# A change to a kernel

A Trainium2 kernel in raw Bass. Each change is traced through the code before it is run; then its result is given, and at the end why.

## The inputs

From the reference program:

~~~python
D_MODEL = 1024
BATCH = 1
SEQ = 256
DEPTH = 2
N_MIXERS = 2
A_HEADS = 8
A_HEAD_DIM = D_MODEL // A_HEADS
MOBA_BLOCK = 256
MOBA_TOPK = 3
MOBA_QCHUNK = 64
R_HEADS = 4
R_QK_DIM = D_MODEL // R_HEADS
R_V_DIM = 2 * D_MODEL // R_HEADS
R_CHUNK = 128
D_FF = 4 * D_MODEL
ROPE_THETA = 10000.0
EPS = 1e-6
NEG = -1e30
N_A = (DEPTH + 1) // 2
N_R = DEPTH // 2
kernel_name = "moba_retention_hybrid_trunk"
_drawn_inputs = setup_inputs
def setup_inputs(seed: int = 0) -> dict:
    key = jax.random.key(seed)
    ks = jax.random.split(key, 12)
    f32 = jnp.float32
    D = D_MODEL
    return {
        "x": jax.random.normal(ks[0], (BATCH, SEQ, D), f32),
        "norm_mix_g": 1.0 + 0.05 * jax.random.normal(ks[1], (DEPTH, D), f32),
        "norm_mlp_g": 1.0 + 0.05 * jax.random.normal(ks[2], (DEPTH, D), f32),
        "a_w_qkv": jax.random.normal(ks[3], (N_A, D, 3 * D), f32) * D ** -0.5,
        "a_q_gain": 1.0 + 0.05 * jax.random.normal(ks[4], (N_A, A_HEAD_DIM), f32),
        "a_k_gain": 1.0 + 0.05 * jax.random.normal(ks[5], (N_A, A_HEAD_DIM), f32),
        "a_w_o": jax.random.normal(ks[6], (N_A, D, D), f32) * D ** -0.5,
        "r_w_in": jax.random.normal(ks[7], (N_R, D, 6 * D), f32) * D ** -0.5,
        "r_w_out": jax.random.normal(ks[8], (N_R, 2 * D, D), f32) * (2 * D) ** -0.5,
        "mlp_w1": jax.random.normal(ks[9], (DEPTH, D, D_FF), f32) * D ** -0.5,
        "mlp_w2": jax.random.normal(ks[10], (DEPTH, D_FF, D), f32) * D_FF ** -0.5,
    }
def setup_inputs(seed=0):
    import zlib
    import numpy as np
    out = dict(_drawn_inputs(seed))
    spreads = {}
    factors = {'a_q_gain': 4.726, 'a_k_gain': 4.112}
    for name, (base, spread) in spreads.items():
        noise = np.random.default_rng([zlib.crc32(name.encode()), seed]).standard_normal(out[name].shape)
        drawn = base * np.exp(spread * noise) if base else spread * noise
        out[name] = __import__('jax').numpy.asarray(drawn.astype(out[name].dtype))
    for name, factor in factors.items():
        out[name] = (out[name] * factor).astype(out[name].dtype)
    return out
~~~

## The kernel

This version passes the check below. Parts that the changes do not touch are left out, as marked.

~~~python
from contextlib import ExitStack, contextmanager
import numpy as np
import concourse.bass as bass
from concourse import mybir
F32 = mybir.dt.float32
F32R = mybir.dt.float32r
BF16 = mybir.dt.bfloat16
ACT = mybir.ActivationFunctionType
ALU = mybir.AluOpType
AX = mybir.AxisListType.X
P = 128
SEQ = 256
D = 1024
FF = 4096
TT = SEQ // P
# ... lines 16 to 18 left out
HR = 4
DK = D // HR
DV = 2 * D // HR
THETA = 10000.0
EPS = 1e-6
NEG = -1e30
RING = 4
AHEAD = RING - 1
CH = 2048
# ... lines 28 to 48 left out
BANK_O = [3, 0]
GAIN = [0, 2, 1, 3]
WO_ORDER = [(0, 0), (1, 0), (0, 1), (1, 1)]
WOUT_ORDER = [(0, 0), (0, 1), (0, 2), (1, 0), (1, 1), (1, 2), (0, 3), (1, 3)]
QKV_ORDER = [0, 2, 1, 3, 4, 5]
SLOTS = 4 * 6 + 4
def attention_schedule():
    at = [[] for _ in range(SLOTS)]
    for k in range(0, SLOTS, 2):
        at[k].append(("split", k // 2 + AHEAD))
    for b in range(4):
# ... lines 60 to 66 stand in the diff
    for h in range(HA):
        at[S_AT[h]] += [("S", h), ("E", h)]
        at[S_AT[h] + 1].append(("N", h))
        at[P_AT[h]].append(("P", h))
# ... lines 71 to 77 stand in the diff
    return at
S_AT = [14, 14, 16, 18, 20, 21, 23, 24]
P_AT = [16, 17, 18, 20, 23, 24, 25, 26]
A_AT = [21, 22, 22, 23, 25, 26, 27, 27]
O_AT = [21, 22, 22, 23, 26, 27, None, None]
SCHEDULE = attention_schedule()
class Ticks:
    def __init__(self, sem):
        self.sem, self.n, self.shift = sem, 0, 0
    def mark(self, instruction):
        instruction.then_inc(self.sem, 1)
        self.n += 1
        return self.n + self.shift
    def now(self):
        return self.n + self.shift
def program(nc, x_in, tables, norm_mix_g, norm_mlp_g, a_w_qkv, a_q_gain, a_k_gain, a_w_o, r_w_in,
            r_w_out, mlp_w1, mlp_w2, out):
    rope_a, rope_r, decay, causal, ident_in = tables
    with ExitStack() as ctx:
        def sb(name, shape, dt=F32):
            return ctx.enter_context(nc.sbuf_tensor(name, shape, dt))
        def sem(name):
            return ctx.enter_context(nc.semaphore(name))
        raw = sb("raw", [P, RING, CH])
        hi = sb("hi", [P, RING, CH], F32R)
        lo = sb("lo", [P, RING, CH], F32R)
        x = sb("x", [P, TT, D])
        h_both = sb("h_both", [P, KD, 2, SEQ], F32R)
        hT_hi, hT_lo = h_both[:, :, 0, :], h_both[:, :, 1, :]
        stage_a = sb("stage_a", [P, 2, 512])
        stage_b = sb("stage_b", [P, 2, 512])
        decay_sb = sb("decay_sb", [P, HR, 384])
        pT = nc.alloc_sbuf_tensor_at("pT", [P, 4, 384], F32, offset=nc.sbuf_base - HR * 384 * 4)
# ... lines 111 to 116 stand in the diff
        ssq = sb("ssq", [P, TT, 2])
        nrm = sb("nrm", [P, 8, TT])
        half = sb("half", [P, 8])
        small = sb("small", [P, 64])
        sb("arena", [P, 2 * KF * SEQ])
        arena_at = nc.sbuf_base - 2 * KF * SEQ * 4
        def at(name, offset, shape, dt=F32):
            return nc.alloc_sbuf_tensor_at(name, shape, dt, offset=arena_at + offset)
        KB = 1024
        aT_hi = at("aT_hi", 0, [P, KF, SEQ], F32R)
        aT_lo = at("aT_lo", 32 * KB, [P, KF, SEQ], F32R)
        qkT = at("qkT", 0, [P, 2, HA, SEQ])
# ... lines 129 to 135 stand in the diff
        gains = at("gains", 63 * KB, [P, 2, P])
        rope_g = at("rope_g", 55 * KB, [P, 2, TT, 2, P])
        mask = at("mask", 59 * KB, [P, 384])
# ... lines 139 to 145 stand in the diff
        scr = ctx.enter_context(nc.psum_tensor("scr", [P, 4, 512], F32))
        raw_ready = [sem(f"raw_ready{s}") for s in range(RING)]
        ident_in_sem = sem("ident_in")
        gains_in = sem("gains_in")
        gainsT_ready = sem("gainsT_ready")
        gcol_ready = sem("gcol_ready")
        tables_in = sem("tables_in")
        tables_r_in = sem("tables_r_in")
# ... lines 154 to 156 left out
        used = sem("used")
        tok0_ready = sem("tok0_ready")
        acc_free = sem("acc_free")
        x_ready = sem("x_ready")
        xT_ready = sem("xT_ready")
        hT_hi_ready = sem("hT_hi_ready")
        hT_ready = sem("hT_ready")
        ssq_ready = sem("ssq_ready")
        dv = Ticks(sem("dve_step"))
        pl = Ticks(sem("pool_step"))
        cross_ready = sem("cross_ready")
        sq_ready = sem("sq_ready")
        aT_hi_ready = sem("aT_hi_ready")
# ... lines 170 to 179 stand in the diff
        s_ready = sem("s_ready")
        m_ready = sem("m_ready")
        e_ready = sem("e_ready")
        p_ready = sem("p_ready")
        pTp_ready = sem("pTp_ready")
        pT_ready = sem("pT_ready")
        o_ready = sem("o_ready")
        oT_hi_ready = sem("oT_hi_ready")
        oT_ready = sem("oT_ready")
        t_ready = sem("t_ready")
        qk_r_ready = sem("qk_r_ready")
        k_cur_ready = sem("k_cur_ready")
        v_r_ready = sem("v_r_ready")
# ... lines 193 to 198 stand in the diff
        zTp_ready = sem("zTp_ready")
        zT_hi_ready = sem("zT_hi_ready")
        zT_ready = sem("zT_ready")
        out_done = sem("out_done")
        def token_chunks(w):
            return w.rearrange("(kg kt p) (n c) -> n kg p kt c", kt=4, p=P, c=NC)
        def feature_chunks(w):
            return w.rearrange("(kt p) (m c) -> m p kt c", p=P, c=MC)
# ... lines 207 to 216 left out
        def _(sp):
            def load(g, s, view, src):
                sp.wait_ge(lo_ready, 4 * g + (s + 1))
                sp.dma_start(view(raw, s), src).then_inc(raw_ready[s], 16)
            def load_w1(layer):
                with sp.Fori(0, 4) as i:
                    for s in range(RING):
# ... lines 224 to 242 left out
            with sp.Fori(0, 2) as i:
                for s in range(RING):
                    load(i + C_QK // 4, s, feat_view, qk_w[i * 4 + s])
            with sp.Fori(0, HR) as h:
                for s in range(RING):
# ... lines 248 to 253 left out
            for n in range(2):
                for t in range(TT):
# ... lines 256 to 260 left out
        def _(pool):
            pool.sem_inc(qk_r_ready, 4)
            pool.dma_start(rope_t[:], rope_a).then_inc(tables_in, 16)
            for i, g in enumerate((a_q_gain, a_k_gain)):
                pool.dma_start(gains[:, i, :], g.broadcast_to([P, P])).then_inc(tables_in, 16)
            pool.dma_start(mask[:], causal).then_inc(tables_in, 16)
            pool.dma_start(rope_r_sb[:], rope_r).then_inc(tables_r_in, 16)
            half_set = pl.mark(nc.gpsimd.memset(half[:], -0.5))
            pool.wait_ge(pl.sem, half_set)
            pool.wait_ge(tables_in, 16 * 4)
            for i in range(2):
                for t in range(TT):
                    for part in range(2):
                        pl.mark(nc.gpsimd.tensor_tensor(rope_g[:, i, t, part, :], rope_t[:, t, part, :],
                                                        gains[:, i, :], ALU.mult))
            npow = 0
            def power(dst, src, n):
                nonlocal npow
                npow += 1
                pool.wait_ge(var_ready, npow)
                nc.gpsimd.tensor_tensor(dst, src, half[:, 0:n], ALU.pow).then_inc(pow_ready, 1)
            def norm_power():
# ... lines 283 to 303 stand in the diff
                norm_power()
            mlp(0)
            norm_power()
            with pool.Fori(0, 2) as i:
                for s in range(4):
                    pool.wait_ge(t_ready, i * 4 + (s + 1))
                    a = stage_a[:, s % 2, :].rearrange("p (two t) -> p two t", two=2)
                    b = stage_b[:, s % 2, :].rearrange("p (two t) -> p two t", two=2)
                    for o in range(2):
                        nc.gpsimd.tensor_tensor(qk_r[:, bass.ds(i * 4 + s, 1), o, :], a[:, o:o + 1, :],
                                                b[:, 1 - o:2 - o, :], ALU.add).then_inc(qk_r_ready, 1)
            for h in range(HR):
                power(small[:, 20:22], small[:, 18:20], TT)
            mlp(1)
        @block.tensor
        def _(pe):
            pe.sem_inc(used, RING)
            def chunk_in(g, s):
                pe.wait_ge(lo_ready, 4 * g + (s + 1 + RING))
            def three(dst, a_hi, a_lo, b_hi, b_lo, first, last):
                nc.tensor.matmul(dst, a_hi, b_hi, start=first, stop=False)
                nc.tensor.matmul(dst, a_hi, b_lo, start=False, stop=False)
                return nc.tensor.matmul(dst, a_lo, b_hi, start=False, stop=last)
            def token_chunk(c_g, s, first, last, k0, bank0, slot, lhs, after=lambda t: None):
                chunk_in(c_g, s)
                for t in range(TT):
                    if first:
                        pe.wait_ge(acc_free, bank0 + (t + 1))
                    for kt in range(4):
                        k = k0 + kt
                        m = three(acc[:, slot + t, :],
# ... lines 335 to 337 left out
                    if t == 0 and last:
                        m.then_inc(tok0_ready, 1)
                    if t == 1:
                        m.then_inc(used, 1)
                    after(t)
            def token_form(g0, s0, n_chunks, bank0, slot, lhs, before=lambda kg: None,
                           between=lambda kg: None):
                for kg in range(n_chunks):
                    before(kg)
                    token_chunk(g0 + (s0 + kg) // RING, (s0 + kg) % RING, kg == 0,
                                kg == n_chunks - 1, 4 * kg, bank0, slot, lhs)
                    between(kg)
            def feature_form(g, s, bank0, hT_need=None):
                chunk_in(g, s)
                pe.wait_ge(acc_free, bank0 + 1)
                for o in range(2):
                    for kt in range(KD):
                        if hT_need is not None and o == 0:
                            pe.wait_ge(hT_ready, hT_need + kt + 1)
                        m = three(acc[:, s, o * SEQ:(o + 1) * SEQ],
# ... lines 358 to 360 left out
                m.then_inc(used, 1)
            def wide_feature_form(g, s, bank0, hT_need=None):
                chunk_in(g, s)
                pe.wait_ge(acc_free, bank0 + 2)
                for o in range(2):
                    bank = acc[:, 2 * (s % 2) + o, :]
                    for kt in range(KD):
                        if hT_need is not None and o == 0:
                            pe.wait_ge(hT_ready, hT_need + kt + 1)
                        nc.tensor.matmul(bank, feat_view(hi, s)[:, kt, o * P:(o + 1) * P],
                                         h_both[:, kt, :, :].rearrange("p b t -> p (b t)"),
                                         start=kt == 0, stop=False)
                        m = nc.tensor.matmul(bank[:, 0:SEQ], feat_view(lo, s)[:, kt, o * P:(o + 1) * P],
                                             hT_hi[:, kt, :], start=False, stop=kt == KD - 1)
                m.then_inc(used, 1)
            def transpose_x(norm, kts):
                for t in range(TT):
                    for kt in kts:
# ... lines 379 to 382 left out
                        m = nc.tensor.transpose(scr[:, kt % 4, t * P:(t + 1) * P],
# ... lines 384 to 386 left out
            def early_x(norm):
                return lambda kg: transpose_x(norm, range(4)) if kg == 0 else None
            hT = (hT_hi, hT_lo)
            pe.wait_ge(ident_in_sem, 16)
            pe.wait_ge(gains_in, 32)
            nc.tensor.transpose(acc[:, 0, 0:4 * KD], gain_rows[:],
                                ident[0:4 * KD, 0:4 * KD]).then_inc(gainsT_ready, 1)
            for n in range(2):
# ... lines 395 to 401 stand in the diff
                    m = nc.tensor.transpose(scr[:, 0, h * P:(h + 1) * P],
                                            rot[:, p_i % 2, h * P:(h + 1) * P], ident[:])
                m.then_inc(rotT_ready, 1)
            def scores(h):
                pe.wait_ge(qkT_ready, 4 + 4 * (h // 4))
                if h >= 1:
                    pe.wait_ge(m_ready, h)
                nc.tensor.matmul(scr[:, 2, 0:P], qkT[:, 0, h, 0:P], qkT[:, 1, h, 0:P],
                                 start=True, stop=True)
                nc.tensor.matmul(scr[:, 2, P:384], qkT[:, 0, h, P:SEQ], qkT[:, 1, h, :],
                                 start=True, stop=True).then_inc(s_ready, 1)
            def transpose_p(h):
# ... lines 414 to 416 left out
                b = scr[:, 1, :]
# ... lines 418 to 421 left out
            def attend(h):
# ... lines 423 to 428 left out
                bank = scr[:, BANK_O[h % 2], :]
                nc.tensor.matmul(bank[:, 0:SEQ], v_att[:, 0, h * P:(h + 1) * P], pT[:, h % 4, 0:SEQ],
                                 start=True, stop=False)
                nc.tensor.matmul(bank[:, P:SEQ], v_att[:, 1, h * P:(h + 1) * P],
                                 pT[:, h % 4, SEQ:384], start=False, stop=True).then_inc(o_ready, 1)
            def behind(k):
                for what, i in SCHEDULE[k]:
                    if what == "T":
                        transpose_rot(i)
                    elif what == "S":
                        scores(i)
                    elif what == "P":
                        transpose_p(i)
                    elif what == "A":
# ... lines 443 to 475 left out
            def z_transposes(h, t):
                pe.wait_ge(z_ready, h * 2 + (t + 1))
                pe.wait_ge(zT_ready, h * 2 + (t + 1))
                for a in range(4):
                    m = nc.tensor.transpose(scr[:, 3, a * P:(a + 1) * P],
                                            sg[:, t, a * P:(a + 1) * P], ident[:])
                m.then_inc(zTp_ready, 1)
            def head(h, first):
                token_form(h + C_VG // 4, 0, 2, h * 4 + B_VG, 0, hT)
                pe.wait_ge(k_cur_ready, h + 1)
                if not first:
                    pe.wait_ge(sT_ready, h)
                for half_d in range(2):
                    nc.tensor.matmul(scr[:, 0, 0:SEQ], k_cur[:, half_d, 0:P],
                                     qk_r[:, bass.ds(h, 1), half_d, :].rearrange("p a t -> p (a t)"),
                                     start=half_d == 0, stop=half_d == 1)
                for half_d in range(2):
                    m = nc.tensor.matmul(scr[:, 0, SEQ:384], k_cur[:, half_d, P:SEQ],
                                         qk_r[:, bass.ds(h, 1), half_d, P:SEQ].rearrange("p a t -> p (a t)"),
                                         start=half_d == 0, stop=half_d == 1)
                m.then_inc(sr_ready, 1)
                if not first:
                    z_transposes(h - 1, 0)
                token_form(h + C_VG // 4, 2, 2, h * 4 + (B_VG + 2), 2, hT,
# ... lines 500 to 510 stand in the diff
            for c, (n, kg) in enumerate(WOUT_ORDER):
                pe.wait_ge(zT_ready, 1 + 2 * (kg + 1))
                token_chunk(C_WOUT // 4 + c // 4, c % 4, kg == 0, kg == 3, 4 * kg, B_WOUT + 2 * n,
                            2 * n, (zT_hi, zT_lo),
                            after=lambda t: z_transposes(HR - 1, c - 1) if c in (1, 2) and t == 1 else
                            transpose_x(3, range(4)) if c == 7 and t == 0 else None)
            transpose_x(3, range(4, KD))
            mlp(1, 3)
        @block.scalar
        def _(act):
            def split(g, s):
                act.wait_ge(raw_ready[s], g * 16 + 16)
                act.wait_ge(used, 4 * g + (s + 1))
                nc.scalar.activation(hi[:, s, :], raw[:, s, :], ACT.Copy).then_inc(hi_ready, 1)
            def split_ahead(g, s):
                split(g + (s + AHEAD) // RING, (s + AHEAD) % RING)
            def norm_hi(norm, kts):
                for kt in kts:
                    act.wait_ge(xT_ready, 8 * norm + kt + 1)
                    nc.scalar.activation(hT_hi[:, kt, :], scr[:, kt % 4, 0:SEQ], ACT.Copy,
                                         scale=gcol[:, GAIN[norm], kt:kt + 1]).then_inc(hT_hi_ready, 1)
            def norm_squares(norm):
                for t in range(TT):
                    for n in range(2):
                        if norm + t + n > 0:
                            act.wait_ge(ssq_ready, 4 * norm + 2 * t + n)
                        nc.scalar.activation(junk[:], x[:, t, n * NC:(n + 1) * NC], ACT.Square,
                                             accum_out=ssq[:, t, n:n + 1]).then_inc(ssq_ready, 1)
            act.dma_start(ident[:], ident_in).then_inc(ident_in_sem, 16)
            for i, g in enumerate((norm_mix_g, norm_mlp_g)):
                act.dma_start(gain_rows[i * 2 * KD:(i + 1) * 2 * KD, :],
                              g.rearrange("l (kt p) -> (l kt) p", p=P)).then_inc(gains_in, 16)
            act.wait_ge(gainsT_ready, 1)
            nc.scalar.copy(gcol[:].rearrange("p a b -> p (a b)"), acc[:, 0, 0:4 * KD]).then_inc(gcol_ready, 1)
            split(0, 0)
            act.wait_ge(gcol_ready, 1)
            norm_hi(0, range(KD))
# ... lines 548 to 564 stand in the diff
                    act.wait_ge(tok0_ready, j + 1)
                else:
                    act.wait_ge(used, 2 * j + 2 + RING)
                if i == 0:
                    act.wait_ge(r_ready, 1)
                nc.scalar.activation(v_att[:, t, i // 2 * 512:(i // 2 + 1) * 512], acc[:, i, :], ACT.Copy,
                                     scale=nrm[:, 1, t:t + 1]).then_inc(v_ready, 1)
            def store_qkT(p_i):
                j, t = p_i // 2, p_i % 2
                act.wait_ge(rotT_ready, p_i + 1)
                nc.scalar.copy(qkT[:, j % 2, 4 * (j // 2):4 * (j // 2) + 4, t * P:(t + 1) * P],
                               scr[:, 0, :].rearrange("p (h t) -> p h t", t=P)
                               ).then_inc(qkT_ready, 1)
            def exponentials(h):
                act.wait_ge(m_ready, h + 1)
                for t, (a, b) in enumerate(((0, P), (P, 384))):
                    nc.scalar.activation(probs[:, h % 3, a:b], probs[:, h % 3, a:b], ACT.Exp,
                                         bias=small[:, 48 + 2 * (h % 4) + t:49 + 2 * (h % 4) + t],
                                         scale=small[:, 24 + 8 * t + h:25 + 8 * t + h],
                                         accum_out=small[:, 56 + 2 * (h % 4) + t:57 + 2 * (h % 4) + t]
                                         ).then_inc(e_ready, 1)
            def store_pT(h):
                act.wait_ge(pTp_ready, h + 1)
                if h >= 4:
                    act.wait_ge(o_ready, h - 3)
                nc.scalar.copy(pT[:, h % 4, :], scr[:, 1, 0:384]).then_inc(pT_ready, 1)
            def head_hi(h):
                act.wait_ge(o_ready, h + 1)
                nc.scalar.activation(oT_hi[:, h, :], scr[:, BANK_O[h % 2], 0:SEQ], ACT.Copy).then_inc(oT_hi_ready, 1)
            for k in range(SLOTS):
                for what, i in SCHEDULE[k]:
# ... lines 596 to 602 stand in the diff
                        v_copy(i)
                    elif what == "E":
                        exponentials(i)
                    elif what == "P":
                        store_pT(i)
                    elif what == "O":
                        head_hi(i)
            for s in range(2, 4):
                split_ahead(C_WO // 4, s)
            norm_hi(1, range(KD))
            def mlp(layer, norm):
# ... lines 614 to 616 left out
                with act.Fori(0, 4) as i:
                    for s in range(4):
                        g = i + C_W1[layer] // 4
                        act.wait_ge(used, g * 4 + (s + 1 + RING))
                        act.wait_ge(aT_ready, i * 4 + (16 * layer + s + 1))
                        sq = stage_a[:, s % 2, :].rearrange("p (o t) -> p o t", o=2)
                        pair = acc[:, 2 * (s % 2):2 * (s % 2) + 2, SEQ:2 * SEQ]
                        nc.scalar.copy(sq, pair).then_inc(cross_ready, 1)
                        split(g + 1, s)
                        act.wait_ge(sq_ready, i * 4 + (16 * layer + s + 1))
                        nc.scalar.activation(aT_hi[:, bass.ds(i * 8 + 2 * s, 2), :], sq,
                                             ACT.Copy).then_inc(aT_hi_ready, 1)
# ... lines 629 to 642 left out
            def store_zT(h, t):
                act.wait_ge(zTp_ready, h * 2 + (t + 1))
                nc.scalar.activation(zT_hi[:, bass.ds(h * 4, 4), t * P:(t + 1) * P],
                                     scr[:, 3, :].rearrange("p (a t) -> p a t", t=P),
                                     ACT.Copy).then_inc(zT_hi_ready, 1)
            def head(h, first):
# ... lines 649 to 651 left out
                nc.scalar.copy(k_cur[:], qk_r[:, bass.ds(h + 4, 1), :, :].rearrange("p a b t -> p (a b) t")
                               ).then_inc(k_cur_ready, 1)
                for s in range(2):
                    split_ahead(h + C_VG // 4, s)
                for t in range(TT):
                    if t == 0:
                        act.wait_ge(tok0_ready, h * 2 + (TOK_VG + 1))
                    else:
# ... lines 660 to 667 stand in the diff
                if not first:
                    store_zT(h - 1, 1)
                split_ahead(h + C_VG // 4, 3)
                for t in range(TT):
                    if t == 0:
                        act.wait_ge(tok0_ready, h * 2 + (TOK_VG + 2))
                    else:
                        act.wait_ge(used, h * 4 + (C_VG + 4 + RING))
                    nc.scalar.activation(sg[:, t, :], acc[:, 2 + t, :], ACT.Silu,
                                         scale=nrm[:, 1, t:t + 1]).then_inc(sg_ready, 1)
                for t in range(TT):
                    act.wait_ge(y_ready, h * 2 + (t + 1))
                    if t == 1:
                        act.wait_ge(yss_ready, h * 2 + 1)
                    elif not first:
                        act.wait_ge(z_ready, h * 2)
                    nc.scalar.activation(junk[:], scr[:, 1 + t, :], ACT.Square,
                                         accum_out=small[:, 16 + t:17 + t]).then_inc(yss_ready, 1)
# ... lines 686 to 696 left out
        def _(dve):
            dve.sem_inc(lo_ready, RING)
            dve.sem_inc(hT_ready, 4)
            dve.sem_inc(acc_free, 4)
            dve.sem_inc(aT_ready, 2)
            dve.sem_inc(zT_ready, 1)
            def split(g, s):
                dve.wait_ge(hi_ready, 4 * g + (s + 1))
                nc.vector.tensor_tensor(lo[:, s, :], raw[:, s, :], hi[:, s, :].bitcast(F32),
                                        ALU.subtract).then_inc(lo_ready, 1)
            def split_ahead(g, s):
                split(g + (s + AHEAD) // RING, (s + AHEAD) % RING)
            def norm_lo(norm, kts):
                for kt in kts:
                    dve.wait_ge(hT_hi_ready, 8 * norm + kt + 1)
                    nc.vector.scalar_tensor_tensor(hT_lo[:, kt, :], scr[:, kt % 4, 0:SEQ],
                                                   gcol[:, GAIN[norm], kt:kt + 1],
                                                   hT_hi[:, kt, :].bitcast(F32), ALU.mult,
                                                   ALU.subtract).then_inc(hT_ready, 1)
            def own(instruction):
                dve.wait_ge(dv.sem, dv.mark(instruction))
            npow = 0
            def power_done():
                nonlocal npow
                npow += 1
                dve.wait_ge(pow_ready, npow)
            def norm_factors(norm):
                dve.wait_ge(ssq_ready, 4 * norm + 4)
                own(nc.vector.tensor_tensor(nrm[:, 0, :], ssq[:, :, 0], ssq[:, :, 1], ALU.add))
                nc.vector.tensor_scalar(nrm[:, 0, :], nrm[:, 0, :], 1.0 / D, EPS, ALU.mult,
# ... lines 727 to 733 stand in the diff
            split(0, 0)
            norm_lo(0, range(KD))
# ... lines 736 to 775 stand in the diff
                for t, (a, b) in enumerate(((0, P), (P, 384))):
                    dv.mark(nc.vector.tensor_tensor_reduce(
                        out=probs[:, h % 3, a:b], in0=scr[:, 2, a:b], in1=mask[:, a:b], scale=1.0,
                        scalar=-3e38, op0=ALU.add, op1=ALU.max, accum_out=mx[:, t:t + 1]))
                dve.wait_ge(dv.sem, dv.now())
                fq = small[:, 24:40].rearrange("p (t h) -> p t h", t=2)[:, :, h]
                nc.vector.scalar_tensor_tensor(small[:, 48 + 2 * (h % 4):50 + 2 * (h % 4)], mx, -1.0, fq,
                                               ALU.mult, ALU.mult).then_inc(m_ready, 1)
            def normalised(h):
                dve.wait_ge(e_ready, 2 * h + 2)
                rs = small[:, 56 + 2 * (h % 4):58 + 2 * (h % 4)]
                own(nc.vector.reciprocal(rs, rs))
                for t, (a, b) in enumerate(((0, P), (P, 384))):
                    i = nc.vector.tensor_scalar(probs[:, h % 3, a:b], probs[:, h % 3, a:b],
                                                rs[:, t:t + 1], None, ALU.mult)
                i.then_inc(p_ready, 1)
            def head_lo(h):
                dve.wait_ge(oT_hi_ready, h + 1)
                nc.vector.tensor_tensor(oT_lo[:, h, :], scr[:, BANK_O[h % 2], 0:SEQ], oT_hi[:, h, :].bitcast(F32),
                                        ALU.subtract).then_inc(oT_ready, 1)
            for k in range(SLOTS):
                for what, i in SCHEDULE[k]:
# ... lines 798 to 806 stand in the diff
                        masked(i)
                    elif what == "N":
                        normalised(i)
                    elif what == "O":
                        head_lo(i)
            def update_x(stage, n, c_last, slot, n_tok, scale=None, tiles=range(TT)):
                for t in tiles:
                    if t == 0:
                        dve.wait_ge(tok0_ready, n_tok + 1)
                    else:
                        dve.wait_ge(used, c_last + 1 + RING)
                    xs = x[:, t, n * NC:(n + 1) * NC]
                    if scale is None:
                        i = nc.vector.tensor_tensor(xs, acc[:, slot + t, :], xs, ALU.add)
                    else:
                        i = nc.vector.scalar_tensor_tensor(xs, acc[:, slot + t, :], nrm[:, 2, t:t + 1],
                                                           xs, ALU.mult, ALU.add)
                    i.then_inc(x_ready, 1)
                    dve.wait_ge(x_ready, 4 * stage + 2 * n + t + 1)
                    dve.sem_inc(acc_free, 1)
# ... lines 827 to 833 left out
            def mlp(layer, norm):
                norm_factors(norm)
                split_ahead(C_W1[layer] // 4, 0)
                with dve.Fori(0, 4) as i:
                    for s in range(4):
                        c = i * 4 + (16 * layer + s)
                        sq = stage_a[:, s % 2, :].rearrange("p (o t) -> p o t", o=2)
                        pair = acc[:, 2 * (s % 2):2 * (s % 2) + 2, 0:SEQ]
                        dve.wait_ge(cross_ready, c + 1)
                        nc.vector.tensor_tensor(sq, pair, sq, ALU.add).then_inc(dv.sem, 1)
                        dve.wait_ge(dv.sem, i * 4 + (dv.n + s + 1))
                        dve.sem_inc(acc_free, 2)
                        nc.vector.scalar_tensor_tensor(sq, sq, 0.0, sq, ALU.max,
                                                       ALU.mult).then_inc(sq_ready, 1)
                        split(i + (C_W1[layer] // 4 + 1), s)
                        k = bass.ds(i * 8 + 2 * s, 2)
                        dve.wait_ge(aT_hi_ready, c + 1)
                        nc.vector.tensor_tensor(aT_lo[:, k, :], sq, aT_hi[:, k, :].bitcast(F32),
                                                ALU.subtract).then_inc(aT_ready, 1)
                dv.n += 16
                for n in range(2):
# ... lines 855 to 861 left out
                    update_x(1 + 2 * layer, n, C_W2[layer] + 8 * n + 7, 2 * n, TOK_W2[layer] + n, scale=2)
# ... lines 863 to 866 left out
            with dve.Fori(0, 2) as i:
                for s in range(4):
                    split_ahead(i + C_QK // 4, s)
                    dve.wait_ge(used, i * 4 + (C_QK + s + 1 + RING))
                    dve.wait_ge(qk_r_ready, i * 8 + (2 * s + 2))
                    bank = acc[:, s, :]
                    nc.vector.tensor_tensor(stage_a[:, s % 2, :], bank,
                                            rope_r_sb[:, 0, :, :].rearrange("p a t -> p (a t)"), ALU.mult
                                            ).then_inc(dv.sem, 1)
                    nc.vector.tensor_tensor(stage_b[:, s % 2, :], bank,
                                            rope_r_sb[:, 1, :, :].rearrange("p a t -> p (a t)"), ALU.mult
                                            ).then_inc(t_ready, 1)
                    dve.wait_ge(t_ready, i * 4 + (s + 1))
                    dve.sem_inc(acc_free, 1)
            dv.n += 8
            def z_lo(h, t):
                dve.wait_ge(zT_hi_ready, h * 2 + (t + 1))
                k = bass.ds(h * 4, 4)
                nc.vector.tensor_tensor(zT_lo[:, k, t * P:(t + 1) * P],
                                        scr[:, 3, :].rearrange("p (a t) -> p a t", t=P),
                                        zT_hi[:, k, t * P:(t + 1) * P].bitcast(F32),
                                        ALU.subtract).then_inc(zT_ready, 1)
            def head(h, first):
                for s in range(2):
                    split_ahead(h + C_VG // 4, s)
# ... lines 892 to 900 stand in the diff
                if not first:
                    z_lo(h - 1, 1)
                split_ahead(h + C_VG // 4, 3)
                dve.wait_ge(sg_ready, h * 2 + 2)
                dve.sem_inc(acc_free, 2)
                dve.wait_ge(yss_ready, h * 2 + 2)
                own_r(nc.vector.tensor_tensor(small[:, 18:20], small[:, 16:18], nrm[:, 4, :], ALU.mult), h, 0)
                nc.vector.tensor_scalar(small[:, 18:20], small[:, 18:20], EPS, None,
                                        ALU.add).then_inc(var_ready, 1)
                dve.wait_ge(pow_ready, h + (npow + 1))
                own_r(nc.vector.tensor_tensor(small[:, 22:24], small[:, 20:22], nrm[:, 1, :], ALU.mult), h, 1)
                for t in range(TT):
                    nc.vector.scalar_tensor_tensor(sg[:, t, :], scr[:, 1 + t, :], small[:, 22 + t:23 + t],
                                                   sg[:, t, :], ALU.mult, ALU.mult).then_inc(z_ready, 1)
            def own_r(instruction, h, k):
                instruction.then_inc(dv.sem, 1)
                dve.wait_ge(dv.sem, h * 2 + (dv.n + k + 1))
# ... lines 918 to 920 left out
            dv.n += 2 * HR
            npow += HR
# ... lines 923 to 933 left out
def shape_tables():
    f = np.float32
    pos = np.arange(SEQ, dtype=f)
    def angles(width):
# ... lines 938 to 940 left out
        return np.cos(a), np.sin(a)
    c, s = angles(P)
    rope_a = np.stack([np.concatenate([c, c], 1), np.concatenate([s, -s], 1)], 1)
    rope_a = np.ascontiguousarray(rope_a.reshape(TT, P, 2, P).transpose(1, 0, 2, 3).astype(f))
    c, s = angles(DK)
    rope_r = np.stack([np.stack([c.T, c.T], 1), np.stack([s.T, -s.T], 1)], 1).astype(f)
    i = np.arange(SEQ)[None, :] - np.arange(P)[:, None]
    decay = np.zeros((P, HR, 384))
    for h in range(HR):
        g = np.where(i >= 0, np.exp(np.log1p(-2.0 ** (-5.0 - h)) * np.maximum(i, 0)), 0.0)
        decay[:, h, :SEQ] = g * DK ** -0.5
        decay[:, h, SEQ:] = g[:, :P] * DK ** -0.5
# ... lines 953 to 958 left out
def kernel(**inputs):
# ... lines 960 to 969 left out
    out = nc.dram_tensor("out_x", (1, SEQ, D), F32, kind="ExternalOutput").ap()
# ... lines 971 to 973 left out
~~~

## The check

Each version is built for the chip and then run in the instruction-level simulator with its race detector on. The run must end, and the outputs must be finite and agree with the reference within bounds. A version can fail by a data race, a semaphore race, a deadlock, NaN or inf, wrong values, a read of memory that it has not written, or a refusal by the build. The simulator fills memory that was never written with NaN and refuses most reads of bytes that still belong to an earlier tile. The race detector takes semaphore waits and drains, with what follows from them, as order. Queue order serves between TensorE's matmuls and transposes, except in the row-tile case below; on another engine it does not order a compute instruction's write after an earlier compute instruction's read, whatever the distance. It also counts as data races, when nothing orders them, two engines on one PSUM bank and 32-partition quadrant, reads included; two matmuls from different row tiles of one tiling mode into one bank and quadrant; and two Pool instructions in which different Q7 cores both read or both write the same 16 partitions, the cores being counted from each operand's start partition. A wait on an engine's compute instruction covers its earlier compute instructions. Most reads of SBUF or PSUM bytes last written under another tensor's name are refused, padding included.

## Change 1, to the kernel above

~~~diff
--- before.py
+++ after.py
@@ -60,7 +60,7 @@
         for t in range(TT):
             p = 2 * b + t
             at[4 * b + 3 + t].append(("raw", p))
-            at[4 * b + 5 + t].append(("rope", p))
+            at[4 * b + 5 + t].append(("var", p))
             at[4 * b + 7 + t].append(("T", p))
     for i in range(4):
         at[4 * (4 + i // 2) + 3 + i % 2].append(("v", i))
@@ -71,7 +71,7 @@
         at[A_AT[h]].append(("A", h))
         if O_AT[h] is not None:
             at[O_AT[h]].append(("O", h))
-    first_to_last = ["O", "split", "N", "T", "v", "raw", "A", "P", "S", "rope", "E"]
+    first_to_last = ["O", "split", "N", "T", "v", "raw", "var", "A", "P", "S", "E"]
     for k in range(SLOTS):
         at[k].sort(key=lambda what: (first_to_last.index(what[0]), what[1]))
     at[SLOTS - 1] += [("O", HA - 2), ("O", HA - 1)]
@@ -111,6 +111,7 @@
         gain_rows = sb("gain_rows", [4 * KD, P])
         rope_r_sb = sb("rope_r_sb", [P, 2, 2, SEQ])
         sT = sb("sT", [P, 384])
+        sT_lo = sb("sT_lo", [P, 384], F32R)
         ident = sb("ident", [P, P])
         gcol = sb("gcol", [P, 4, KD])
         junk = sb("junk", [P, 512], BF16)
@@ -129,7 +130,6 @@
         v_att = at("v_att", 16 * KB, [P, TT, D])
         oT_hi = at("oT_hi", 24 * KB, [P, HA, SEQ], F32R)
         oT_lo = at("oT_lo", 32 * KB, [P, HA, SEQ], F32R)
-        q_raw = at("q_raw", 40 * KB, [P, 2, 512])
         rot = at("rot", 44 * KB, [P, 2, 512])
         probs = at("probs", 48 * KB, [P, 3, 384])
         rope_t = at("rope_t", 61 * KB, [P, TT, 2, P])
@@ -139,7 +139,9 @@
         zT_hi = at("zT_hi", 0, [P, 16, SEQ], F32R)
         zT_lo = at("zT_lo", 16 * KB, [P, 16, SEQ], F32R)
         qk_r = at("qk_r", 32 * KB, [P, 8, 2, SEQ])
-        v_r = at("v_r", 48 * KB, [P, TT, DV])
+        v_hi = at("v_hi", 48 * KB, [P, TT, DV], F32R)
+        v_lo = at("v_lo", 58 * KB, [P, TT, DV], F32R)
+        sT_hi = at("sT_hi", 62 * KB, [P, 384], F32R)
         sg = at("sg", 52 * KB, [P, TT, DV])
         k_cur = at("k_cur", 56 * KB, [P, 2, SEQ])
         acc = ctx.enter_context(nc.psum_tensor("acc", [P, 4, 512], F32))
@@ -170,10 +172,12 @@
         aT_ready = sem("aT_ready")
         var_ready = sem("var_ready")
         pow_ready = sem("pow_ready")
+        tables_g_ready = sem("tables_g_ready")
         r_ready = sem("r_ready")
-        raw_qk = sem("raw_qk")
-        u_ready = sem("u_ready")
-        rot_ready = sem("rot_ready")
+        squares_qk = sem("squares_qk")
+        rope_read = sem("rope_read")
+        rot_sum_ready = sem("rot_sum_ready")
+        k_scaled = sem("k_scaled")
         rotT_ready = sem("rotT_ready")
         qkT_ready = sem("qkT_ready")
         v_ready = sem("v_ready")
@@ -193,6 +197,9 @@
         sg_ready = sem("sg_ready")
         sr_ready = sem("sr_ready")
         sT_ready = sem("sT_ready")
+        sT_full_ready = sem("sT_full_ready")
+        sT_hi_ready = sem("sT_hi_ready")
+        v_hi_ready = sem("v_hi_ready")
         y_ready = sem("y_ready")
         yss_ready = sem("yss_ready")
         z_ready = sem("z_ready")
@@ -283,21 +290,21 @@
                 power(nrm[:, 1, :], nrm[:, 0, :], TT)
             norm_power()
             pool.wait_ge(pl.sem, pl.now())
+            pool.sem_inc(tables_g_ready, 1)
             for p_i in range(8):
                 j, t = p_i // 2, p_i % 2
-                raw4 = q_raw[:, p_i % 2, :].rearrange("p (h d) -> p h d", d=P)
-                cos, sin = [rope_g[:, j % 2, t, part, :].unsqueeze(1).broadcast_to([P, 4, P])
-                            for part in range(2)]
-                pool.wait_ge(raw_qk, 2 * p_i + 1)
-                if p_i >= 2:
-                    pool.wait_ge(rotT_ready, p_i - 1)
-                    pool.wait_ge(rot_ready, p_i - 1)
-                nc.gpsimd.tensor_tensor(rot[:, p_i % 2, :].rearrange("p (h d) -> p h d", d=P),
-                                        raw4, cos, ALU.mult).then_inc(u_ready, 1)
-                nc.gpsimd.tensor_tensor(stage_b[:, p_i % 2, :].rearrange("p (h d) -> p h d", d=P),
-                                        raw4, sin, ALU.mult).then_inc(u_ready, 1)
-                power(small[:, 8 + 4 * (p_i % 2):12 + 4 * (p_i % 2)],
-                      small[:, 4 * (p_i % 2):4 * (p_i % 2) + 4], 4)
+                ss = small[:, 4 * t:4 * t + 4]
+                if j % 2 == 0:
+                    at_q = 24 + 8 * t + 4 * (j // 2)
+                    power(small[:, at_q:at_q + 4], ss, 4)
+                else:
+                    pw = small[:, 8 + 4 * t:12 + 4 * t]
+                    power(pw, ss, 4)
+                    r4 = rot[:, t, :].rearrange("p (h d) -> p h d", d=P)
+                    pool.wait_ge(pow_ready, npow)
+                    pool.wait_ge(rot_sum_ready, p_i + 1)
+                    nc.gpsimd.tensor_tensor(r4, r4, pw.unsqueeze(2).broadcast_to([P, 4, P]),
+                                            ALU.mult).then_inc(k_scaled, 1)
             pool.wait_ge(oT_ready, HA)
             pool.dma_start(decay_sb[:], decay).then_inc(tables_r_in, 16)
             def mlp(layer):
@@ -395,7 +402,10 @@
                 pe.wait_ge(x_in_ready[n], 16)
                 transpose_x(0, range(4 * n, 4 * n + 4))
             def transpose_rot(p_i):
-                pe.wait_ge(rot_ready, p_i + 1)
+                if p_i // 2 % 2 == 0:
+                    pe.wait_ge(rot_sum_ready, p_i + 1)
+                else:
+                    pe.wait_ge(k_scaled, 2 * (p_i // 4) + p_i % 2 + 1)
                 if p_i >= 1:
                     pe.wait_ge(qkT_ready, p_i)
                 for h in range(4):
@@ -500,11 +510,12 @@
                            between=lambda kg: z_transposes(h - 1, 1) if not first and kg == 0 else None)
                 pe.wait_ge(sT_ready, h + 1)
                 pe.wait_ge(v_r_ready, h * 2 + 2)
-                nc.tensor.matmul(scr[:, 1, :], sT[:, 0:P], v_r[:, 0, :],
-                                 start=True, stop=True).then_inc(y_ready, 1)
-                nc.tensor.matmul(scr[:, 2, :], sT[:, P:SEQ], v_r[:, 0, :], start=True, stop=False)
-                nc.tensor.matmul(scr[:, 2, :], sT[:, SEQ:384], v_r[:, 1, :],
-                                 start=False, stop=True).then_inc(y_ready, 1)
+                def decayed(dst, columns, t, first_term, last_term):
+                    return three(dst, sT_hi[:, columns], sT_lo[:, columns], v_hi[:, t, :], v_lo[:, t, :],
+                                 first_term, last_term)
+                decayed(scr[:, 1, :], slice(0, P), 0, True, True).then_inc(y_ready, 1)
+                decayed(scr[:, 2, :], slice(P, SEQ), 0, True, False)
+                decayed(scr[:, 2, :], slice(SEQ, 384), 1, False, True).then_inc(y_ready, 1)
             head(0, True)
             with pe.Fori(1, HR) as h:
                 head(h, False)
@@ -548,17 +559,19 @@
             split(0, 1)
             norm_squares(0)
             split(0, 2)
-            def raw_copy(p_i):
+            def head_squares(p_i):
                 j, t = p_i // 2, p_i % 2
-                if t == 0:
-                    act.wait_ge(tok0_ready, j + 1)
+                act.wait_ge(rope_read, p_i + 1)
+                if p_i == 0:
+                    act.wait_ge(ssq_ready, 4)
                 else:
-                    act.wait_ge(used, 2 * j + 2 + RING)
-                bank = acc[:, p_i % 4, :]
+                    act.wait_ge(squares_qk, 4 * p_i)
                 if p_i >= 2:
-                    act.wait_ge(rot_ready, p_i - 1)
-                nc.scalar.copy(q_raw[:, p_i % 2, :], bank).then_inc(raw_qk, 1)
-                nc.scalar.activation(stage_a[:, p_i % 2, :], bank, ACT.Square).then_inc(raw_qk, 1)
+                    act.wait_ge(pow_ready, p_i)
+                for h in range(4):
+                    nc.scalar.activation(junk[:, h * P:(h + 1) * P], acc[:, p_i % 4, h * P:(h + 1) * P],
+                                         ACT.Square, accum_out=small[:, 4 * t + h:4 * t + h + 1]
+                                         ).then_inc(squares_qk, 1)
             def v_copy(i):
                 j, t = 4 + i // 2, i % 2
                 if t == 0:
@@ -596,7 +609,7 @@
                     if what == "split":
                         split(i // 4, i % 4)
                     elif what == "raw":
-                        raw_copy(i)
+                        head_squares(i)
                     elif what == "T":
                         store_qkT(i)
                     elif what == "v":
@@ -660,8 +673,10 @@
                         act.wait_ge(used, h * 4 + (C_VG + 2 + RING))
                     if not first:
                         act.wait_ge(y_ready, h * 2)
-                    nc.scalar.activation(v_r[:, t, :], acc[:, t, :], ACT.Copy,
-                                         scale=nrm[:, 2, t:t + 1]).then_inc(v_r_ready, 1)
+                    nc.scalar.activation(v_hi[:, t, :], acc[:, t, :], ACT.Copy,
+                                         scale=nrm[:, 2, t:t + 1]).then_inc(v_hi_ready, 1)
+                act.wait_ge(sT_full_ready, h + 1)
+                nc.scalar.activation(sT_hi[:], sT[:], ACT.Copy).then_inc(sT_hi_ready, 1)
                 if not first:
                     store_zT(h - 1, 0)
                 split_ahead(h + C_VG // 4, 2)
@@ -727,7 +742,6 @@
                                         ALU.add).then_inc(var_ready, 1)
                 power_done()
                 own(nc.vector.tensor_tensor(nrm[:, 2, :], nrm[:, 1, :], nrm[:, 1, :], ALU.mult))
-                own(nc.vector.tensor_scalar(nrm[:, 3, :], nrm[:, 2, :], 1.0 / P, None, ALU.mult))
                 nc.vector.tensor_scalar(nrm[:, 4, :], nrm[:, 2, :], 1.0 / DV, None,
                                         ALU.mult).then_inc(r_ready, 1)
                 dve.wait_ge(r_ready, norm + 1)
@@ -736,40 +750,46 @@
             split(0, 1)
             norm_factors(0)
             split(0, 2)
-            def head_variance(p_i):
-                t = p_i % 2
-                ss = small[:, 4 * (p_i % 2):4 * (p_i % 2) + 4]
-                dve.wait_ge(raw_qk, 2 * p_i + 2)
-                dve.sem_inc(acc_free, 1)
-                own(nc.vector.reduce_sum(ss, stage_a[:, p_i % 2, :].rearrange("p (h d) -> p h d", d=P),
-                                         axis=AX))
-                nc.vector.tensor_scalar(ss, ss, nrm[:, 3, t:t + 1], EPS, ALU.mult,
-                                        ALU.add).then_inc(var_ready, 1)
+            own(nc.vector.tensor_scalar(nrm[:, 5, :], nrm[:, 0, :], EPS, None, ALU.mult))
+            own(nc.vector.tensor_scalar(nrm[:, 6, :], nrm[:, 0, :], EPS * P, None, ALU.mult))
+            dve.wait_ge(tables_g_ready, 1)
             def rope(p_i):
                 j, t = p_i // 2, p_i % 2
-                u4 = stage_b[:, p_i % 2, :].rearrange("p (h d) -> p h d", d=P)
-                r4 = rot[:, p_i % 2, :].rearrange("p (h d) -> p h d", d=P)
-                pw = small[:, 8 + 4 * (p_i % 2):12 + 4 * (p_i % 2)]
-                dve.wait_ge(u_ready, 2 * p_i + 2)
-                for o in range(2):
-                    a, b = slice(o * 64, o * 64 + 64), slice((1 - o) * 64, (1 - o) * 64 + 64)
-                    dv.mark(nc.vector.tensor_tensor(r4[:, :, a], r4[:, :, a], u4[:, :, b], ALU.add))
-                power_done()
+                raw4 = acc[:, p_i % 4, :].rearrange("p (h d) -> p h d", d=P)
+                cos, sin = [rope_g[:, j % 2, t, part, :].unsqueeze(1).broadcast_to([P, 4, P])
+                            for part in range(2)]
+                u4 = stage_b[:, t, :].rearrange("p (h d) -> p h d", d=P)
+                r4 = rot[:, t, :].rearrange("p (h d) -> p h d", d=P)
+                if t == 0:
+                    dve.wait_ge(tok0_ready, j + 1)
+                else:
+                    dve.wait_ge(used, 2 * j + 2 + RING)
+                if p_i >= 2:
+                    dve.wait_ge(rotT_ready, p_i - 1)
+                sin_done = dv.mark(nc.vector.tensor_tensor(u4, raw4, sin, ALU.mult))
+                nc.vector.tensor_tensor(r4, raw4, cos, ALU.mult).then_inc(rope_read, 1)
+                dve.wait_ge(dv.sem, sin_done)
+                dve.wait_ge(rope_read, p_i + 1)
+                ur = stage_b[:, t, :].rearrange("p (h o d) -> p h o d", o=2, d=64)[:, :, ::-1, :]
+                rr = rot[:, t, :].rearrange("p (h o d) -> p h o d", o=2, d=64)
+                nc.vector.tensor_tensor(rr, rr, ur, ALU.add).then_inc(rot_sum_ready, 1)
+            def head_variance(p_i):
+                j, t = p_i // 2, p_i % 2
+                ss = small[:, 4 * t:4 * t + 4]
+                dve.wait_ge(squares_qk, 4 * p_i + 4)
+                dve.sem_inc(acc_free, 1)
                 if j % 2 == 0:
-                    heads = slice(24 + 8 * t + 4 * (j // 2), 28 + 8 * t + 4 * (j // 2))
-                    dve.wait_ge(dv.sem, dv.now())
-                    nc.vector.tensor_scalar(small[:, heads], pw, nrm[:, 1, t:t + 1],
-                                            float(P) ** -0.5, ALU.mult,
-                                            ALU.mult).then_inc(rot_ready, 1)
+                    i = nc.vector.tensor_scalar(ss, ss, nrm[:, 6, t:t + 1], None, ALU.add)
                 else:
-                    own(nc.vector.tensor_scalar(pw, pw, nrm[:, 1, t:t + 1], None, ALU.mult))
-                    nc.vector.tensor_tensor(r4, r4, pw.unsqueeze(2).broadcast_to([P, 4, P]),
-                                            ALU.mult).then_inc(rot_ready, 1)
+                    i = nc.vector.tensor_scalar(ss, ss, 1.0 / P, nrm[:, 5, t:t + 1], ALU.mult, ALU.add)
+                i.then_inc(var_ready, 1)
+            npow += 8
             def v_left(i):
                 dve.wait_ge(v_ready, i + 1)
                 dve.sem_inc(acc_free, 1)
             def masked(h):
                 dve.wait_ge(s_ready, h + 1)
+                dve.wait_ge(pow_ready, 1 + 4 * (h // 4) + 2)
                 if h >= 3:
                     dve.wait_ge(pTp_ready, h - 2)
                 mx = small[:, 40 + 2 * (h % 4):42 + 2 * (h % 4)]
@@ -798,9 +818,9 @@
                     if what == "split":
                         split(i // 4, i % 4)
                     elif what == "raw":
+                        rope(i)
+                    elif what == "var":
                         head_variance(i)
-                    elif what == "rope":
-                        rope(i)
                     elif what == "v":
                         v_left(i)
                     elif what == "S":
@@ -892,9 +912,17 @@
                 dve.wait_ge(sr_ready, h + 1)
                 nc.vector.tensor_tensor(sT[:], scr[:, 0, 0:384],
                                         decay_sb[:, bass.ds(h, 1), :].rearrange("p a t -> p (a t)"),
-                                        ALU.mult).then_inc(sT_ready, 1)
+                                        ALU.mult).then_inc(sT_full_ready, 1)
+                for t in range(TT):
+                    dve.wait_ge(v_hi_ready, h * 2 + (t + 1))
+                    nc.vector.scalar_tensor_tensor(v_lo[:, t, :], acc[:, t, :], nrm[:, 2, t:t + 1],
+                                                   v_hi[:, t, :].bitcast(F32), ALU.mult,
+                                                   ALU.subtract).then_inc(v_r_ready, 1)
                 dve.wait_ge(v_r_ready, h * 2 + 2)
                 dve.sem_inc(acc_free, 2)
+                dve.wait_ge(sT_hi_ready, h + 1)
+                nc.vector.tensor_tensor(sT_lo[:], sT[:], sT_hi[:].bitcast(F32),
+                                        ALU.subtract).then_inc(sT_ready, 1)
                 if not first:
                     z_lo(h - 1, 0)
                 split_ahead(h + C_VG // 4, 2)
~~~

### Trace

Step 1, the hunks in order.
- Schedule: "rope" at 4b+5+t becomes "var"; "raw" stays at 4b+3+t. The sort list follows.
- Memory: `sT_lo` is new in SBUF. `q_raw` and `v_r` go. `v_hi` (48 KB), `v_lo` (58 KB) and `sT_hi` (62 KB) are new in the arena.
- Semaphores: `tables_g_ready`, `rope_read`, `rot_sum_ready`, `squares_qk`, `k_scaled`, `sT_full_ready`, `sT_hi_ready`, `v_hi_ready` are added; `raw_qk`, `u_ready`, `rot_ready` go.
- Pool: only powers and the k scaling remain.
- PE: `transpose_rot` waits change; `decayed` uses three fp32r products.
- ACT: `head_squares` replaces `raw_copy`; the retention head writes `v_hi`, `sT_hi`.
- DVE: `rope` reads PSUM; `head_variance` changes; `nrm` rows 5 and 6 are new and row 3 goes; `masked` waits on `pow_ready`; the retention head writes `v_lo`, `sT_lo`.

Step 2, space. Bytes per partition: raw, hi, lo 98304; x 8192; h_both 16384; stages 8192; decay 6144; gain_rows 512; rope_r_sb 4096; sT 1536; sT_lo 1536; ident 512; gcol 128; junk 1024; ssq 16 (32 padded); nrm 64; half 32; small 256; arena 65536. The sum is 212480 with padding. The Trainium skill's SBUF page gives about 208 KiB usable, so only a few hundred bytes remain. It fits, provided nothing unseen takes more.

Step 3, arena overlaps. In retention: zT 0–32 KB, qk_r 32–48, v_hi 48–52, sg 52–56, k_cur 56–58, v_lo 58–62, sT_hi 62–63.5. These are disjoint. Older names there (probs, rope_g, mask, rope_t, gains and aT_lo among them) are finished. Each part of a new tensor is written before its first read.

Step 4, slots. raw p falls at 3,4,7,8,11,12,15,16; var at 5,6,9,10,13,14,17,18; T at 7,8,11,12,15,16,19,20. Does `rope(p)` hang on `rotT_ready, p_i - 1`? p=2 at slot 7 needs T0 at PE slot 7, which needs `rot_sum_ready` 1 from slot 3. p=6 at slot 15 needs T4, fed by rope 4 at slot 11. p=7 at slot 16 needs T5, and T precedes P and S in the slot. Before it on DVE, N 0 and N 1 at slot 15 need E at slot 14, fed by masked 0 and 1. No cycle appears.

Step 5, accumulator banks. DVE reads `acc[:, p_i % 4, :]` twice, and the second read increments `rope_read`. ACT waits `rope_read, p_i + 1`, so the two engines are ordered on the bank. `acc_free` comes after `squares_qk, 4 * p_i + 4`. The j=2, t=0 group needs a count of 5, that is var 0 at slot 5, and PE reaches it at slot 8. The j=4 group needs 9: var 4 at slot 13 against PE slot 16. j=5 needs var 6 and 7 (slots 17, 18) against slots 20 and 21. `v_left` 0 at slot 19 comes after var 7, so the counts name the right banks.

Step 6, the sums in `small`. `accum_out` at 4t overwrites what power p-2 read. `pow_ready, p_i` equals one norm power plus powers 0 to p-2: exact. junk: p=0 waits `ssq_ready, 4`; later trips wait `squares_qk, 4 * p_i`. Within a trip the columns differ.

Step 7, Pool. Power p waits `var_ready` p+2, met by the norm and var p. `pw` is read at p=2 and rewritten at p=6; is that write ordered after the read on Pool itself? var 6 follows rope 6, which waits `rotT_ready` 5; that follows T2, which waits `k_scaled` 1. Closed. p=7 goes through rope 7, `rotT_ready` 6 and T3. The `k_scaled` targets 2*(p//4)+p%2+1 are 1,2,3,4 for p=2,3,6,7. Every Pool operand starts at partition 0.

Step 8, rope values. u = raw·sin, r = raw·cos, then r adds u with halves swapped by `[:, :, ::-1, :]`, the same pairing as the removed two-slice loop. Is the operand legal? It has three free dimensions, 4, 2 and 64, with steps 128, -64 and 1; the Trainium skill describes tensor_tensor as three 3-D patterns and places partitions outside the step pairs. Whether the slicing accepts a negative step cannot be proved from the printed lines. In-place reads wait `sin_done` and `rope_read`. `rope_g` comes from Pool behind `pool.wait_ge(pl.sem, pl.now())` and `tables_g_ready`. u is rewritten two trips later behind `rotT_ready`.

Step 9, factors. The old q factor was P^-½·rstd·(ss·rstd²/P+eps)^-½. With v = 1/rstd² in row 0 this is (ss+eps·P·v)^-½, which is row 6. The k factor is (ss/P+eps·v)^-½, which is row 5. Row 0 still holds v, since the power writes row 1. q factors land at 24+8t+4(j//2), the columns `fq` reads. `masked` waits 3 for h<4 (norm, p0, p1) and 7 for h≥4 (through p5). ACT's exponentials follow `m_ready`. `npow += 8` makes the next norm wait 10, matching Pool's count.

Step 10, retention order, heads 0, 1, 3. DVE: `sr_ready` h+1, sT, then `v_lo` after each `v_hi_ready`, then `sT_lo` after `sT_hi_ready`. ACT: v_hi, then `sT_full_ready`, then sT_hi. PE issues `sr_ready` before needing either, and its chunk 3 comes from the s=0 split issued earlier. No ring of waits.

Step 11, retention rewrites. v_hi of h waits `y_ready, h * 2`, so PE's reads are over; sT_hi follows on the same queue after that wait. v_lo and sT_lo inherit it through `v_hi_ready` and `sT_hi_ready`. sT is rewritten after `sr_ready`, which PE issues after `sT_ready, h`, itself after both splits of sT. Does DVE collide with ACT on acc? DVE reads bank t only after ACT's read of bank t, and ACT has moved to bank t+1. `acc_free` comes after `v_r_ready, h * 2 + 2`.

Step 12, `decayed`. `three` starts with first only on its first matmul: bank 1 True, bank 2 True then False. Stationary is [128,128], moving 512 fp32r, one bank. Each `y_ready` sits on the last product. v_lo uses the same `nrm[:, 2]` scale as v_hi, so hi plus lo reproduces the old v_r.

Step 13, junk after attention. The next norm's squares write junk; squares of p=7 are waited on by DVE at var 7, before any x update that ACT's later path depends on. The call itself is in omitted lines.

Step 14, weighing. No fault was found. The riskiest new access is the double PSUM read in `rope` followed by ACT's squares, closed by `act.wait_ge(rope_read, p_i + 1)`. Remaining doubts are the spare bytes and the reversed slice. The forecast is a pass.

Verdict before the run: it passes the check (chance of passing: 77 in 100).

### Result

The version passed the check. It also gave the right result on a Trainium2 chip.

## Why change 1 passed

A near version failed with a data race:

~~~text
PsumBankConflict: PSUM bank conflict (core 0): DVE READ(acc) and the earlier Activation READ(acc) both use PSUM bank 0, partitions 0-31, and nothing orders them: the earlier instruction is Activation instruction #25 and engine DVE is only synchronized with Activation instructions through #21.
Prior Instruction I-3823 : ACT Activation out=[dt.bfloat16@junk_set+384:[[512, 128], [1, 128]], dt.float32@small_set+3:[[64, 128], [1, 1]]] in=[dt.float32@acc_set+384:[[2048, 128], [1, 128]], 0, 1, 0] func=ActivationFunctionType.Square  update:S[squares_qk]++1
[cut]
~~~

From that version to this one (the hunks that bear on the fault; 3 others are left out):

~~~diff
--- before.py
+++ after.py
@@ -175,4 +176,5 @@
         r_ready = sem("r_ready")
         squares_qk = sem("squares_qk")
+        rope_read = sem("rope_read")
         rot_sum_ready = sem("rot_sum_ready")
         k_scaled = sem("k_scaled")
@@ -560,8 +562,5 @@
             def head_squares(p_i):
                 j, t = p_i // 2, p_i % 2
-                if t == 0:
-                    act.wait_ge(tok0_ready, j + 1)
-                else:
-                    act.wait_ge(used, 2 * j + 2 + RING)
+                act.wait_ge(rope_read, p_i + 1)
                 if p_i == 0:
                     act.wait_ge(ssq_ready, 4)
@@ -768,9 +767,13 @@
                 if p_i >= 2:
                     dve.wait_ge(rotT_ready, p_i - 1)
-                dv.mark(nc.vector.tensor_tensor(u4, raw4, sin, ALU.mult))
-                own(nc.vector.tensor_tensor(r4, raw4, cos, ALU.mult))
+                sin_done = dv.mark(nc.vector.tensor_tensor(u4, raw4, sin, ALU.mult))
+                nc.vector.tensor_tensor(r4, raw4, cos, ALU.mult).then_inc(rope_read, 1)
+                dve.wait_ge(dv.sem, sin_done)
+                dve.wait_ge(rope_read, p_i + 1)
                 ur = stage_b[:, t, :].rearrange("p (h o d) -> p h o d", o=2, d=64)[:, :, ::-1, :]
                 rr = rot[:, t, :].rearrange("p (h o d) -> p h o d", o=2, d=64)
                 nc.vector.tensor_tensor(rr, rr, ur, ALU.add).then_inc(rot_sum_ready, 1)
+            def head_variance(p_i):
+                j, t = p_i // 2, p_i % 2
                 ss = small[:, 4 * t:4 * t + 4]
                 dve.wait_ge(squares_qk, 4 * p_i + 4)
~~~

The riskiest point is that `rope` now reads the `acc` bank on DVE while `head_squares` reads the same bank on ACT. `act.wait_ge(rope_read, p_i + 1)` keeps it right. `rope_read` is incremented by `nc.vector.tensor_tensor(r4, raw4, cos, ALU.mult)`, DVE's second and last read of the bank, and a wait on it covers the earlier `sin` product. `acc_free` rises only after `squares_qk, 4 * p_i + 4`, so PE's next write follows both readers.

The near version let ACT wait only on `tok0_ready` or `used`, the same PE events that release DVE. The message names the Square into `junk_set+384` and `small_set+3`, that is p_i 0, h 3, reading `acc_set+384` in bank 0. DVE was synchronised with ACT only through #21 and the Square is #25. Its partner is likely one of the two products of `rope(0)`; the printed text does not name it.

The deciding rule, in the message and on the skill's PSUM page, is that two engines may not use one bank and quadrant at once, reads included. That page measures ScalarE-read against VectorE-read raising the error on 20 of 20 executes. The near version on a chip: not run.

The kernel before the change was safe because ACT alone read these banks and DVE took `stage_a` and `stage_b`.

The trace in hindsight. The forecast was right, and step 5 decided it: the second DVE read increments `rope_read` and ACT waits for it.

`token_chunk` takes its `acc_free` waits one per token, the t = 1 wait after the `after(t)` of t = 0, and a chunk spans two slots (one split every second slot), which fits "against slots 20 and 21" in step 5.

The result settles the spare bytes of step 2 and the reversed slice of step 8: the build took both, and the chip run gave right values. Step 13, and the PE slot numbers in steps 4 and 5, lean on left-out lines.

To carry over. When a change makes a second engine read a PSUM bank directly, check that, where the two share a quadrant, one reader is ordered behind the other's last read of that bank, as here by a wait on it; a shared wait on the matmul that filled it orders neither reader against the other.
